# A change to a kernel

A Trainium2 kernel in raw Bass for eight cores. Each change is traced through the code before it is run; then its result is given, and at the end why.

## The inputs

From the reference program:

~~~python
D_MODEL = 1024
BATCH = 1
SEQ = 16384
DEPTH = 1
W_A = 3 * D_MODEL // 2
CONV_K = 3
CHUNK = 128
DH_B = 128
H_B = D_MODEL // DH_B
W_B = H_B * DH_B
D_FF = 4 * D_MODEL
N_PROJ = 3 * W_A + 2 * W_B + 2 * D_MODEL
LN_EPS = 1e-5
ALPHA = (2.0 * DEPTH) ** 0.25
BETA = (8.0 * DEPTH) ** -0.25
OFF_BA = 0
OFF_CA = OFF_BA + W_A
OFF_HA = OFF_CA + W_A
OFF_UB = OFF_HA + W_A
OFF_VB = OFF_UB + W_B
OFF_GA = OFF_VB + W_B
OFF_GB = OFF_GA + D_MODEL
kernel_name = "hybrid_shortconv_gmlp_deepnorm_encoder"
def setup_inputs(seed: int = 0) -> dict:
    key = jax.random.key(seed)
    ks = jax.random.split(key, 20)
    L = DEPTH
    def nrm(k, shape, scale):
        return jax.random.normal(k, shape, jnp.float32) * scale
    return {
        "x": nrm(ks[0], (BATCH, SEQ, D_MODEL), 1.0),
        "w_in": nrm(ks[1], (L, D_MODEL, N_PROJ), D_MODEL ** -0.5),
        "b_gate": nrm(ks[2], (L, 2 * D_MODEL), 0.02),
        "conv_w": nrm(ks[3], (L, CONV_K, W_A), CONV_K ** -0.5),
        "v_norm_g": 1.0 + nrm(ks[4], (L, W_B), 0.02),
        "v_norm_b": nrm(ks[5], (L, W_B), 0.02),
        "w_s": nrm(ks[6], (L, H_B, CHUNK, CHUNK), CHUNK ** -0.5),
        "b_s": 1.0 + nrm(ks[7], (L, H_B, CHUNK), 0.02),
        "w_pa": nrm(ks[8], (L, W_A, D_MODEL), W_A ** -0.5),
        "w_pb": nrm(ks[9], (L, W_B, D_MODEL), W_B ** -0.5),
        "w_o": nrm(ks[10], (L, D_MODEL, D_MODEL), BETA * D_MODEL ** -0.5),
        "ln1_g": 1.0 + nrm(ks[11], (L, D_MODEL), 0.02),
        "ln1_b": nrm(ks[12], (L, D_MODEL), 0.02),
        "w_ff1": nrm(ks[13], (L, D_MODEL, D_FF), BETA * D_MODEL ** -0.5),
        "w_ff2": nrm(ks[14], (L, D_FF, D_MODEL), BETA * D_FF ** -0.5),
        "ln2_g": 1.0 + nrm(ks[15], (L, D_MODEL), 0.02),
        "ln2_b": nrm(ks[16], (L, D_MODEL), 0.02),
    }
~~~

## The kernel

This version passes the check below. Parts that the changes do not touch are left out, as marked.

~~~python
import numpy as np
import concourse.bass as bass
import concourse.mybir as mybir
from concourse.bass_utils import run_bass_kernel_spmd
from contextlib import ExitStack
F32 = mybir.dt.float32
BF16 = mybir.dt.bfloat16
AF = mybir.ActivationFunctionType
ALU = mybir.AluOpType
NCORES = 8
D = 1024
SEQ = 16384
TOK = SEQ // NCORES
T = 1024
ST = TOK // T
W_A = 1536
D_FF = 4096
OFF_BA, OFF_CA, OFF_HA, OFF_UB, OFF_VB, OFF_GA, OFF_GB = 0, 1536, 3072, 4608, 5632, 6656, 7680
LN_EPS = 1e-5
ALPHA = float(2.0 ** 0.25)
NS = 8
TW = 1040
TH = T + 2
THIRD = TH // 3
N_WARM = 10
CV_CW0, CV_CW1, CV_CW2, CV_BGA, CV_BGB, CV_VG, CV_VB = 0, 12, 24, 36, 44, 52, 60
NCV = 84
PIECES = tuple((k, 1) for k in range(8))
W_PIECES = (tuple((k, 1) for k in range(8)), ((0, 1), (1, 1), (2, 1), (3, 1), (4, 2), (6, 2)))
F2_ORDER = ("M5", "M3", "M2", "M6", "M4", "M1", "M7")
F2_PLAIN = {"M2": 0, "M5": 1}
F2_PLACE = {"M3": 0, "M4": 1, "M1": 2, "M6": 3, "M7": 4}
F2_BY_CHUNK = ("M5", "M3", "M2", "M6", "M4")
def weight_blocks():
    blocks = []
    def add(name, k0, nk, cols):
        blocks.append((name, k0, nk, cols))
        return len(blocks) - 1
    p = {"A": [None] * 6, "U": [None] * 4, "YZ": [], "F1": [], "F2": []}
    def add_a(g):
        ch = ((OFF_CA + g * 256, 256), (OFF_HA + g * 256, 256))
        lo = add("w_in", 0, 4, ch)
        hi = add("w_in", 4, 4, ch)
        p["A"][g] = (lo, hi, add("w_in", 0, 8, ((OFF_BA + g * 256, 256),)))
    def add_u(g):
        p["U"][g] = add("w_in", 0, 8, ((OFF_UB + g * 256, 256),))
    for g in range(5):
        add_a(g)
    add_u(0)
    add_u(1)
    add_a(5)
    add_u(2)
    add_u(3)
    for g in range(4):
        c = ((g * 256, 256),)
        p["YZ"].append((
            add("w_pa", 0, 6, c),
            add("w_pa", 6, 6, c),
            add("w_in", 0, 8, ((OFF_GA + g * 256, 256),)),
            add("w_pb", 0, 8, c),
            add("w_in", 0, 8, ((OFF_GB + g * 256, 256),)),
        ))
    p["F1"] = [add("w_ff1", 0, 8, ((g * 256, 256),)) for g in range(16)]
    p["F2"] = [[add("w2q" if m in F2_PLAIN else "scratch", q * 4, 4, ((0, 512),)) for q in range(4)] for m in F2_ORDER]
    return blocks, p
W_BLOCKS, W_PLAN = weight_blocks()
NBLK = len(W_BLOCKS)
NWB = W_PLAN["F2"][0][0]
BY_SP = [name == "scratch" for name, _, _, _ in W_BLOCKS]
OPENED = (0, 1, 3, 4)
def third_no(st, ca, i):
    return (24 if st else 0) + (ca - (0 if st else 4)) * 3 + i
def ab_no(st, ca, half):
    return (st * 12 + ca) * 2 + half
def y_no(st, oc, name, half):
    at = ("ya", "ga", "yb", "gb").index(name)
    return st * 64 + oc * 8 + (half * 4 + at if oc == 7 else at * 2 + half)
def gate_no(st, oc, name, half):
    at = ("ga", "gb").index(name)
    return st * 32 + oc * 4 + (half * 2 + at if oc == 7 else at * 2 + half)
def f1_no(st, fc, half):
    return st * 64 + (half * 16 + fc if fc < 16 else 32 + (fc - 16) * 2 + half)
V_SLOTS = {(5, 0): 0, (5, 2): 1, (6, 0): 2, (6, 1): 3, (6, 2): 4, (7, 0): 5, (7, 1): 6, (7, 2): 7}
V_AT = {tt: at for at, tt in V_SLOTS.items()}
def side_bank(st, at):
    ca, slot = at
    return 2 * ((third_no(st, ca, 2) + 1) % 2) if slot == 2 else 4
def side_steps(st, ca, slot):
    if st and 1 <= ca <= 4 and slot == 2:
        yield "tail", ca - 1, 0
    if (ca, slot) in V_SLOTS:
        yield "v", V_SLOTS[ca, slot], 0
    if st == 0 and (ca, slot) == (6, 3):
        yield "cc", 0, 0
    if (ca, slot) == (7, 3):
        yield "wide", 1, 0
    if ca >= 8:
        yield "su", 2 * (ca - 8) + slot // 2, slot % 2
def a_steps(st):
    for ca in range(0 if st else 4, 12):
        for i in range(3):
            yield "third", ca, i
            if i:
                yield from side_steps(st, ca, i - 1)
        yield "conv", ca, 0
        yield from side_steps(st, ca, 2)
        for half in range(2):
            yield "b", ca, half
        yield from side_steps(st, ca, 3)
Y_ORDER = [(name, half) for name in ("ya", "ga", "yb", "gb") for half in range(2)]
Y_ORDER_END = [(name, half) for half in range(2) for name in ("ya", "ga", "yb", "gb")]
def y_steps():
    for oc in range(8):
        for name, half in (Y_ORDER_END if oc == 7 else Y_ORDER):
            yield oc, name, half
O_EARLY = ((), (("mid", 0),), (("xbf", 0), ("mid", 1)), (("xbf", 1), ("mid", 2)), (("xbf", 2), ("mid", 3)),
           (("xbf", 3),), (("mid", 4),), (("xbf", 4), ("mid", 5)))
O_LATE = {0: (("xbf", 5), ("mid", 6)), 3: (("xbf", 6), ("mid", 7)), 6: (("xbf", 7),)}
def f1_steps():
    for half in range(2):
        for fc in range(16):
            yield fc, half
    for fc in range(16, 32):
        for half in range(2):
            yield fc, half
F2_BANK = {"M5": 0, "M3": 4, "M2": 0, "M6": 4, "M4": 0, "M1": 4, "M7": 4}
F2_INTO = {
    "M5": ((0, 1, 1, True), (0, 0, -1, True)),
    "M3": ((0, 1, 1, False),),
    "M2": ((1, 0, 1, True), (1, 1, -1, True)),
    "M6": ((1, 1, 1, False),),
    "M4": ((1, 0, 1, False), (0, 0, 1, False)),
    "M1": ((1, 1, 1, False),),
    "M7": ((0, 0, 1, False),),
}
N_INTO = 4 * sum(len(v) for v in F2_INTO.values())
def into_done(st, m, t):
    n = st * N_INTO
    for other in F2_ORDER[:F2_ORDER.index(m)]:
        n += 4 * len(F2_INTO[other])
    if st == ST - 1 and (m == "M7" or (m, t) == ("M1", 3)):
        n += 1
    return n + (t + 1) * len(F2_INTO[m])
def m_no(st, m, t):
    return st * 28 + F2_ORDER.index(m) * 4 + t
PRE_A = {5: 0, 7: 1, 9: 2, 11: 3}
PRE_Y = {1: 4, 2: 5, 3: 6, 4: 7, 5: 8, 6: 9}
PRE_F = {9: 10, 17: 11, 25: 12, 33: 13, 41: 14, 49: 15}
N_EARLY = 10
def pre_buffer(k):
    if k % 2:
        return 1, k // 2
    return (0, k // 2) if k < N_EARLY else (2, (k - N_EARLY) // 2)
AFF_AT = {12 + 3 * tt: tt for tt in range(8)}
def agg_no(st, tt):
    return st * 8 + (tt - 4 if tt >= 4 else tt + 4)
END_DVE = (5, 7, 1, 2, 3)
END_POOL = (4, 6, 0)
END_ACT = (4, 5, 6, 7, 1, 0, 2, 3)
O_FIRST = (2, 3, 0, 1, 4, 5, 6, 7)
O_SECOND = (2, 3, 4, 5, 6, 7, 0, 1)
O_BANKS = (3, 4, 5, 0, 3, 4, 6, 7)
O_HALO_BANKS = (2, 2, 1, 2)
SCALE_AT = {0: 1, 1: 2, 3: 3, 2: 4}
def block_uses():
    uses = {}
    for g, (lo, hi, b) in enumerate(W_PLAN["A"]):
        uses[lo] = uses[hi] = ("ch", g, 0)
        uses[b] = ("b", g, 0)
    for g, u in enumerate(W_PLAN["U"]):
        uses[u] = ("u", g, 0)
    for g, ids in enumerate(W_PLAN["YZ"]):
        for i, name in zip(ids, ("ya", "ya", "ga", "yb", "gb")):
            uses[i] = (name, g, 0)
    for g, i in enumerate(W_PLAN["F1"]):
        uses[i] = ("f1", g, 0)
    for n, ids in enumerate(W_PLAN["F2"]):
        for q, i in enumerate(ids):
            uses[i] = ("f2", n, q)
    return uses
USES = block_uses()
def build_program():
    nc = bass.Bass("TRN2", target_bir_lowering=False)
    x_d = nc.dram_tensor("x", [TOK, D], F32, kind="ExternalInput").ap()
    xh_d = nc.dram_tensor("xhT", [128, ST * 16], F32, kind="ExternalInput").ap()
    xT_d = nc.dram_tensor("xT", [ST * 1024, T], F32, kind="ExternalInput").ap()
    w0_d = nc.dram_tensor("wfirst", [2 * 1024, 512], F32, kind="ExternalInput").ap()
    wb_d = nc.dram_tensor("wblk", [NWB * 128, 2048], F32, kind="ExternalInput").ap()
    w2_d = nc.dram_tensor("w2q", [16 * 128, 2048], F32, kind="ExternalInput").ap()
    sc_d = nc.dram_tensor("scratch", [5 * 4 * 128, 2048], BF16, kind="Internal").ap()
    wg_d = nc.dram_tensor("wbig", [2 * 128, 8192], F32, kind="ExternalInput").ap()
    cv_d = nc.dram_tensor("colvecs", [128, NCV], F32, kind="ExternalInput").ap()
    wsT_d = nc.dram_tensor("wsT", [128, 1024], F32, kind="ExternalInput").ap()
    bs_d = nc.dram_tensor("bsrow", [1, 1024], F32, kind="ExternalInput").ap()
    g2_d = nc.dram_tensor("ln2g", [1, 1024], F32, kind="ExternalInput").ap()
    b2_d = nc.dram_tensor("ln2b", [1, 1024], F32, kind="ExternalInput").ap()
    g1_d = nc.dram_tensor("ln1g", [1, 1024], F32, kind="ExternalInput").ap()
    b1_d = nc.dram_tensor("ln1b", [1, 1024], F32, kind="ExternalInput").ap()
    y_d = nc.dram_tensor("y", [TOK, D], F32, kind="ExternalOutput").ap()
    with ExitStack() as es:
        def sb(name, shape, dt):
            return es.enter_context(nc.sbuf_tensor(name, shape, dt))
        def sem(name):
            return es.enter_context(nc.semaphore(name))
        def sems(name, n):
            return [sem(f"{name}{i}") for i in range(n)]
        regP = sb("regP", [128, 32768], BF16)
        regQ = sb("regQ", [128, 8192], F32)
        regR = sb("regR", [128, 8, TW], BF16)
        ring = sb("ring", [128, NS, 2048], BF16)
        bigW = sb("bigW", [128, 8, 1024], BF16)
        t4 = [sb(f"t4_{i}", [128, 1032], F32) for i in range(5)]
        t2 = [sb(f"t2_{i}", [128, 512], F32) for i in range(4)]
# ... lines 214 to 217 left out
        ones = sb("ones", [128, 128], F32)
        xhf = sb("xhf", [128, ST * 16], F32)
        hy = sb("hy", [128, 4, 4], F32)
        colv = sb("colv", [128, NCV], F32)
# ... lines 222 to 226 left out
        ps = es.enter_context(nc.psum_tensor("ps", [128, 8, 512], F32))
# ... lines 228 to 268 left out
        a_neg, a_sq, a_relu, a_root, a_u = sem("a_neg"), sem("a_sq"), sem("a_relu"), sem("a_root"), sem("a_u")
# ... lines 270 to 277 left out
        def landed(i):
            return 16 * sum(1 for j in range(i % NS, i + 1, NS) if j not in OPENED and BY_SP[j % NBLK] == BY_SP[i % NBLK])
        def block(st, b):
            i = st * NBLK + b
            nk, ncol = W_BLOCKS[b][2], sum(n for _, n in W_BLOCKS[b][3])
            return ring[:, i % NS, 0:nk * ncol].rearrange("p (k n) -> p k n", k=nk)
# ... lines 284 to 299 left out
        with nc.Block() as block_:
            @block_.tensor
            def _(e):
                def group(bank, pairs, done=None, n=512, o=0):
                    for k, (l, r) in enumerate(pairs):
                        i = e.matmul(ps[:, bank, o:o + n], lhsT=l, rhs=r, start=k == 0, stop=k == len(pairs) - 1)
                    if done is not None:
                        i.then_inc(done, 1)
                def slot_ready(st, b):
                    i = st * NBLK + b
                    if i not in OPENED:
                        e.wait_ge((l_fslot if BY_SP[b] else l_slot)[i % NS], landed(i))
                def opening():
                    first = [[ring[:, 3 * s + i, :].rearrange("p (k n) -> p k n", k=4) for i in range(2)] for s in range(2)]
                    def part(s, gi, kc, start, stop):
                        j, half, kind = gi // 4, gi // 2 % 2, gi % 2
                        return e.matmul(ps[:, gi, :], lhsT=first[s][kc // 4][:, kc % 4, kind * 256 + j * 128:kind * 256 + (j + 1) * 128],
                                        rhs=xT[:, kc, half * 512:(half + 1) * 512], start=start, stop=stop)
                    def halo(ca, n):
                        kind, kc, j = n // 8, n % 8, ca % 2
                        return e.matmul(ps[:, O_HALO_BANKS[ca], 2 * kind:2 * kind + 2],
                                        lhsT=first[ca // 2][kc // 4][:, kc % 4, kind * 256 + j * 128:kind * 256 + (j + 1) * 128],
                                        rhs=xT[:, kc, T:TH], start=kc == 0, stop=kc == 7)
# ... lines 323 to 387 left out
                    for k in range(8):
                        ca, half, bank = k // 2, k % 2, O_BANKS[k]
                        WB = block(0, W_PLAN["A"][ca // 2][2])
# ... lines 391 to 413 left out
                def stage_a(st):
                    for kind, a, b in a_steps(st):
                        if kind == "third":
# ... lines 417 to 429 left out
                            for p in range(2):
                                if t in (0, 1):
                                    e.wait_ge(*((d_a, 4), (a_hy, 3), (a_hy, 4), (d_a, 5))[2 * t + p])
                                elif t in (24, 25):
                                    e.wait_ge(d_f2, into_done(0, "M4", bank + p))
                                elif i == 0 and ca - 1 in (5, 6, 7):
                                    e.wait_ge(a_gv, st * 8 + V_SLOTS[ca - 1, 2] + 1)
                                elif i == 0 and ca - 1 >= 8:
                                    e.wait_ge((d_m, a_gu)[p], st * 16 + 4 * (ca - 1 - 8) + 3)
                                else:
                                    e.wait_ge((a_c, d_ch)[p], t - 1)
                                group(bank + p, [((lo if kc < 4 else hi)[:, kc % 4, p * 256 + j * 128:p * 256 + (j + 1) * 128], xT[:, kc, i * THIRD:(i + 1) * THIRD]) for kc in range(8)],
                                      pe_ch, THIRD)
                        elif kind == "b":
                            ca, half = a, b
                            ib = W_PLAN["A"][ca // 2][2]
                            W = block(st, ib)
                            if ca % 2 == 0 and half == 0:
                                slot_ready(st, ib)
                            if st and ca == 0:
                                e.wait_ge(d_f2, into_done(0, "M7", 2 + half))
                            else:
                                e.wait_ge(d_a, ab_no(st, ca, half) - 1)
                            group(6 + half, [(W[:, kc, (ca % 2) * 128:(ca % 2 + 1) * 128], xT[:, kc, half * 512:(half + 1) * 512]) for kc in range(8)], pe_b)
                        elif kind == "v":
                            tt = a
                            ts = slice(tt * 128, (tt + 1) * 128)
                            bank = side_bank(st, V_AT[tt])
                            if V_AT[tt][1] == 2:
                                e.wait_ge(a_c, third_no(st, V_AT[tt][0], 2))
                                e.wait_ge(d_ch, third_no(st, V_AT[tt][0], 2))
                            elif tt == 0:
                                e.wait_ge(l_wide, 32 * st + 16)
                                if st:
                                    e.wait_ge(d_f2, into_done(0, "M7", 1))
                                else:
                                    e.wait_ge(d_a, 6)
                            elif st == 0 and tt == 5:
                                e.wait_ge(d_cc, 8)
                            else:
                                e.wait_ge(a_gv, st * 8 + tt)
                            for kc in range(8):
                                for c in range(2):
                                    i = e.matmul(ps[:, bank + c, :], lhsT=xT[:, kc, ts], rhs=bigW[:, kc, c * 512:(c + 1) * 512], start=kc == 0, stop=kc == 7)
                            i.then_inc(pe_v, 1)
                        elif kind == "cc":
                            e.wait_ge(p_mem, 3)
                            e.wait_ge(l_wsf, 16)
                            e.wait_ge(a_gv, 5)
                            for h in range(8):
                                i = e.matmul(ps[:, 4 + h // 4, (h % 4) * 128:(h % 4 + 1) * 128], lhsT=ones[:], rhs=wsf[:, h * 128:(h + 1) * 128], start=True, stop=True)
                            i.then_inc(pe_cc, 1)
                        elif kind == "su":
                            h, half = a, b
                            n = st * 16 + h * 2 + half
                            U = block(st, W_PLAN["U"][h // 2])
                            at = (8 + h // 2, h % 2 * 2 + half)
                            bank = side_bank(st, at)
                            if (h, half) == (0, 0):
                                e.wait_ge(l_ws, 16)
                                e.wait_ge(a_gv, st * 8 + 8)
                            elif at[1] == 2:
                                e.wait_ge(a_c, third_no(st, at[0], 2))
                                e.wait_ge(d_ch, third_no(st, at[0], 2))
                            else:
                                e.wait_ge(d_m, n - (at[1] == 3))
                            if h == 0:
                                e.wait_ge(a_vn, st * 8 + half * 4 + 4)
                            for c in range(4):
                                i = e.matmul(ps[:, bank, c * 128:(c + 1) * 128], lhsT=vn_sb[:, half * 4 + c, h * 128:(h + 1) * 128], rhs=wsTb[:, h, :], start=True, stop=True)
                            i.then_inc(pe_s, 1)
                            if h % 2 == 0 and half == 0:
                                slot_ready(st, W_PLAN["U"][h // 2])
                            if (h, half) != (0, 0) and at[1] != 2:
                                e.wait_ge(a_gu, n - (at[1] == 3))
                            group(bank + 1, [(U[:, kc, (h % 2) * 128:(h % 2 + 1) * 128], xT[:, kc, half * 512:(half + 1) * 512]) for kc in range(8)], pe_u)
                def stage_y(st):
                    for oc, name, half in y_steps():
                        ids = W_PLAN["YZ"][oc // 2]
                        js = slice((oc % 2) * 128, (oc % 2 + 1) * 128)
                        hs = slice(half * 512, (half + 1) * 512)
                        bank = 2 * ("ya", "ga", "yb", "gb").index(name) + half
                        fresh = oc % 2 == 0 and half == 0
                        if name == "ya":
                            if oc == 0:
                                e.wait_ge(d_a, ab_no(st, 11, half) + 1)
                                e.wait_ge((d_m, a_gu)[half], st * 16 + 15)
                            else:
                                e.wait_ge(d_gate, gate_no(st, oc - 1, "ga", half) + 1)
                            if fresh:
                                slot_ready(st, ids[0])
                                slot_ready(st, ids[1])
                            p0, p1 = block(st, ids[0]), block(st, ids[1])
                            group(bank, [((p0 if k < 6 else p1)[:, k % 6, js], a_sb[:, k, hs]) for k in range(12)], pe_y)
                        elif name == "yb":
                            if oc == 0:
                                e.wait_ge(d_bb, st * 16 + 15 + half)
                                e.wait_ge(*((d_m, st * 16 + 16), (a_gu, st * 16 + 16))[half])
                            else:
                                e.wait_ge(d_gate, gate_no(st, oc - 1, "gb", half) + 1)
                            if fresh:
                                slot_ready(st, ids[3])
                            W = block(st, ids[3])
                            group(bank, [(W[:, k, js], bb_sb[:, k, hs]) for k in range(8)], pe_y)
                        else:
                            if oc == 0 and name == "ga":
                                e.wait_ge(*((a_c, third_no(st, 11, 2) + 1), (d_ch, third_no(st, 11, 2) + 1))[half])
                            elif oc == 0:
                                e.wait_ge(d_a, ab_no(st, 11, half) + 1)
                            else:
                                e.wait_ge(a_sig, gate_no(st, oc - 1, name, half) + 1)
                            ig = ids[2 if name == "ga" else 4]
                            if fresh:
                                slot_ready(st, ig)
                            W = block(st, ig)
                            group(bank, [(W[:, k, js], xT[:, k, hs]) for k in range(8)], pe_y)
                def stage_o(st):
                    e.wait_ge(l_wide, 32 * st + 32)
                    for tt in range(8):
                        ts = slice(tt * 128, (tt + 1) * 128)
                        bank = 2 * (tt % 4)
                        if tt % 4 == 0:
                            e.wait_ge(d_z, st * 16 + 15 + tt // 4)
                        if tt in (0, 2):
                            e.wait_ge(d_gate, gate_no(st, 7, ("ga", "gb")[tt // 2], 1) + 1)
                        elif tt in (1, 3):
                            e.wait_ge(a_sig, gate_no(st, 7, ("ga", "gb")[tt // 2], 1) + 1)
                        else:
                            e.wait_ge(d_o, st * 8 + tt - 3)
                        for kc in range(8):
                            for c in range(2):
                                i = e.matmul(ps[:, bank + c, :], lhsT=z_sb[:, kc, ts], rhs=bigW[:, kc, c * 512:(c + 1) * 512], start=kc == 0, stop=kc == 7)
                        i.then_inc(pe_o, 1)
                def stage_f1(st):
                    for fc, half in f1_steps():
                        n = f1_no(0, fc, half)
                        ib = W_PLAN["F1"][fc // 2]
                        W = block(st, ib)
                        if fc == 0:
                            for tt in range(half * 4, half * 4 + 4):
                                e.wait_ge(l_x1T[tt], 16 * st + 16)
                        if fc % 2 == 0 and half == 0:
                            slot_ready(st, ib)
                        if n < 8:
                            e.wait_ge(d_o, st * 8 + 4 + n // 2 + 1)
                        else:
                            e.wait_ge(a_relu, st * 64 + n - 7)
                        group(n % 8, [(W[:, kc, (fc % 2) * 128:(fc % 2 + 1) * 128], x1T[:, kc, half * 512:(half + 1) * 512]) for kc in range(8)], pe_f1)
                def stage_f2(st):
                    for g, m in enumerate(F2_ORDER):
                        left = {"M5": xs, "M3": hid[:, 0:16, 0:512], "M2": xs, "M6": hid[:, 0:16, 512:1024],
                                "M4": hid[:, 16:32, 512:1024], "M1": hid[:, 0:16, 0:512], "M7": hid[:, 16:32, 0:512]}[m]
                        onto = m in ("M6", "M7")
                        def operands_ready(q):
                            slot_ready(st, W_PLAN["F2"][g][q])
                            if m in ("M5", "M2", "M6"):
                                e.wait_ge(d_x, st * 20 + {"M5": 0, "M2": 4, "M6": 8}[m] + q + 1)
                            elif q == 0 and m == "M3":
                                e.wait_ge(d_hid, st * 64 + 64)
                            elif q == 0 and m in ("M1", "M7"):
                                e.wait_ge(d_x, st * 20 + {"M7": 16, "M1": 20}[m])
                        def bank_ready(t):
                            if m in ("M5", "M3"):
                                e.wait_ge(a_relu, st * 64 + 56 + F2_BANK[m] + t + 1)
                            else:
                                e.wait_ge(d_f2, into_done(st, {"M2": "M5", "M6": "M3", "M4": "M2", "M1": "M6", "M7": "M1"}[m], t))
                        def product(q, t, k, bank, c=0, n=512):
                            W = block(st, W_PLAN["F2"][g][q])
                            return e.matmul(ps[:, bank, 0:n], lhsT=left[:, 4 * q + k, t * 128:(t + 1) * 128], rhs=W[:, k, c:c + n],
                                            start=q == 0 and k == 0 and not onto, stop=q == 3 and k == 3, skip_group_check=onto)
                        if m in F2_BY_CHUNK:
                            for q in range(4):
                                operands_ready(q)
                                for t in range(4):
                                    if q == 0:
                                        bank_ready(t)
                                    for k in range(4):
                                        i = product(q, t, k, F2_BANK[m] + t)
                                    if q == 3:
                                        i.then_inc(pe_f2, 1)
                                if q < 3:
                                    i.then_inc(pe_fq, 1)
                            continue
                        for t in range(4):
                            bank_ready(t)
                            split = st == ST - 1 and t == 3
                            if split and m == "M1":
                                e.wait_ge(d_f2, into_done(st, "M4", 3))
                            for c, n, bank in ((0, 256, 3), (256, 256, 7)) if split else ((0, 512, F2_BANK[m] + t),):
                                for q in range(4):
                                    if t == 0:
                                        operands_ready(q)
                                    for k in range(4):
                                        i = product(q, t, k, bank, c, n)
                                    if t == 3 and q < 3 and (c or not split):
                                        i.then_inc(pe_fq, 1)
                                if m == "M7" or not split or c:
                                    i.then_inc(pe_f2, 1)
                opening()
                for st in range(ST):
                    stage_a(st)
                    stage_y(st)
                    stage_o(st)
                    stage_f1(st)
                    stage_f2(st)
            @block_.scalar
            def _(e):
                def scale(ca, hc, cv):
                    e.activation(out=cv[:, 0:1024], in_=hc[:, 1:1025], func=AF.Identity, scale=colv[:, CV_CW1 + ca:CV_CW1 + ca + 1]).then_inc(a_scale, 1)
                def edge(hc):
                    e.activation(out=hc[:, 0:1], in_=hc[:, 1026:1027], func=AF.Copy).then_inc(a_edge, 1)
                def place_halo(st):
                    e.activation(out=xT[:, :, T:TH], in_=xhf[:, st * 16:(st + 1) * 16].rearrange("p (k n) -> p k n", k=8), func=AF.Copy).then_inc(a_xh, 1)
                def opening():
                    e.wait_ge(d_zero, 1)
                    e.activation(out=junk2[:], in_=regP[:, 0:8], func=AF.Copy)
                    for i in range(2):
                        e.wait_ge(l_sw[i], 16)
                        e.activation(out=ring[:, 0, i * 512:i * 512 + 256], in_=sw[:, i * 512:i * 512 + 256], func=AF.Copy).then_inc(a_cast, 1)
                    e.wait_ge(l_xh, 16)
                    place_halo(0)
                    for s in range(2):
                        for gi in (0, 2, 4, 6):
                            j, half = gi // 4, gi // 2 % 2
                            e.wait_ge((pe_o1, pe_o2)[s], gi + 1)
                            e.activation(out=hcs[2 * s + j][:, 1 + half * 512:513 + half * 512], in_=ps[:, gi, :], func=AF.Copy).then_inc(a_spill, 1)
                    e.wait_ge(l_cv, 16)
                    def halo_copy(ca):
                        e.wait_ge(pe_oh, ca + 1)
                        e.activation(out=hy[:, ca, :], in_=ps[:, O_HALO_BANKS[ca], 0:4], func=AF.Copy).then_inc(a_hy, 1)
                    def opened_edge(ca):
                        e.wait_ge(d_halo, ca + 1)
                        edge(hcs[ca])
                    e.wait_ge(p_mul, 2)
                    scale(0, hcs[0], cvs[0])
                    e.wait_ge(p_mul, 4)
                    scale(1, hcs[1], cvs[1])
                    halo_copy(0)
                    opened_edge(0)
                    halo_copy(1)
                    opened_edge(1)
                    e.wait_ge(p_mul, 7)
                    scale(3, hcs[3], cvs[3])
                    halo_copy(2)
                    opened_edge(2)
                    e.wait_ge(p_mul, 8)
                    scale(2, hcs[2], cvs[2])
                    halo_copy(3)
                    opened_edge(3)
                def norm(st, tt):
                    e.wait_ge(p_v, 3 * (st * 8 + tt) + 3)
                    e.activation(out=vn_sb[:, tt, :], in_=rq[tt], func=AF.Identity, scale=stat[tt][:, 15:16], bias=stat[tt][:, 21:22]).then_inc(a_vn, 1)
                def stage_a(st):
                    for kind, a, b in a_steps(st):
                        if kind == "third":
                            ca, i = a, b
                            t = third_no(st, ca, i)
                            hc = t4[ca % 2]
                            e.wait_ge(pe_ch, 2 * t + 1)
                            if i == 0:
                                e.wait_ge(d_tap, 2 * (st * 12 + ca) - (6 if (st, ca) in ((0, 4), (0, 5)) else 2))
                            e.activation(out=hc[:, 1 + i * THIRD:1 + (i + 1) * THIRD], in_=ps[:, 2 * (t % 2), 0:THIRD], func=AF.Copy).then_inc(a_c, 1)
                        elif kind == "conv":
                            ca = a
                            e.wait_ge(d_ch, third_no(st, ca, 2) + 1)
                            edge(t4[ca % 2])
                            if st and ca == 0:
                                e.wait_ge(d_aff, 8)
                            elif (st, ca) == (0, 4):
                                e.wait_ge(d_tap, 2 * 2 + 2)
                            elif (st, ca) == (0, 5):
                                e.wait_ge(d_tap, 2 * 3 + 2)
                            elif st and ca == 1:
                                e.wait_ge(d_a, ab_no(0, 11, 1) + 1)
                            else:
                                e.wait_ge(d_a, ab_no(st, ca - 2, 1) + 1)
                            scale(ca, t4[ca % 2], t4[2 + ca % 2])
                        elif kind == "v":
                            tt = a
                            e.wait_ge(pe_v, st * 8 + tt + 1)
                            if st:
                                e.wait_ge(l_y[tt], 16)
                            elif tt < 4:
                                e.wait_ge(p_mul, 8)
                            elif tt < 6:
                                e.wait_ge(d_a, 8)
                            else:
                                e.wait_ge(d_cc, 8)
                            e.activation(out=rq[tt].rearrange("p (a b) -> p a b", a=2), in_=ps[:, side_bank(st, V_AT[tt]):side_bank(st, V_AT[tt]) + 2, :], func=AF.Gelu_apprx_tanh).then_inc(a_gv, 1)
                            if tt:
                                norm(st, tt - 1)
                        elif kind == "su":
                            h, half = a, b
                            n = st * 16 + h * 2 + half
                            if n == st * 16:
                                norm(st, 7)
                            e.wait_ge(pe_u, n + 1)
                            if n % 16 >= 2:
                                e.wait_ge(d_bb, n - 1)
                            elif st:
                                e.wait_ge(d_hid, 64)
                            e.activation(out=t2[2 * (n % 2)][:], in_=ps[:, side_bank(st, (8 + h // 2, h % 2 * 2 + half)) + 1, :], func=AF.Gelu_apprx_tanh).then_inc(a_gu, 1)
                def stage_y(st):
                    for oc, name, half in y_steps():
                        if name in ("ya", "yb"):
                            continue
                        at = ("ga", "gb").index(name)
                        bank = 2 + 4 * at + half
                        e.wait_ge(pe_y, y_no(st, oc, name, half) + 1)
                        if oc == 0:
                            e.wait_ge(d_bb, st * 16 + 16)
                        else:
                            e.wait_ge(d_z, st * 16 + (oc - 1) * 2 + half + 1)
                        e.activation(out=t2[2 * at + half][:], in_=ps[:, bank, :], func=AF.Sigmoid,
                                     bias=colv[:, (CV_BGA, CV_BGB)[at] + oc:(CV_BGA, CV_BGB)[at] + oc + 1]).then_inc(a_sig, 1)
                def stage_o(st):
                    if st == 0:
                        e.wait_ge(l_sc[0], 32 * 5)
                    for tt in range(8):
                        e.wait_ge(d_o, st * 8 + tt + 1)
                        e.activation(out=st1[tt][:, 1:2], in_=st1[tt][:, 0:1], func=AF.Copy, scale=-1.0 / D).then_inc(a_neg, 1)
                        e.wait_ge(a_neg, st * 8 + tt + 1)
                        e.activation(out=junk, in_=rq[tt], func=AF.Square, bias=st1[tt][:, 1:2], accum_out=st1[tt][:, 2:3]).then_inc(a_sq, 1)
                def stage_f1(st):
                    for fc, half in f1_steps():
                        n = f1_no(st, fc, half)
                        e.wait_ge(pe_f1, n + 1)
                        if n % 64 < 4:
                            e.wait_ge(d_z, st * 16 + 16)
                        else:
                            e.wait_ge(d_hid, n - 3)
                        e.activation(out=t2[n % 4][:], in_=ps[:, n % 8, :], func=AF.Relu).then_inc(a_relu, 1)
                opening()
                for st in range(ST):
                    stage_a(st)
                    stage_y(st)
                    stage_o(st)
                    stage_f1(st)
                    if st + 1 < ST:
                        place_halo(st + 1)
                    else:
                        for tt in END_ACT:
                            if tt in END_POOL:
                                e.wait_ge(p_m, END_POOL.index(tt) + 1)
                                e.activation(out=rq[tt], in_=rq[tt], func=AF.Identity, scale=st2[tt][:, 21:22], bias=st2[tt][:, 22:23]).then_inc(a_u, 1)
                            else:
                                e.wait_ge(d_agg, agg_no(st, tt) + 1)
                                e.activation(out=st2[tt][:, 20:21], in_=st2[tt][:, 19:20], func=AF.Sqrt, bias=chalf[:, 1:2]).then_inc(a_root, 1)
            @block_.vector
            def _(e):
                def taps(ca, hc, cv, n):
                    e.scalar_tensor_tensor(out=cv[:, 0:1024], in0=hc[:, 0:1024], scalar=colv[:, CV_CW0 + ca:CV_CW0 + ca + 1], in1=cv[:, 0:1024], op0=ALU.mult, op1=ALU.add).then_inc(d_tap, 1)
                    e.wait_ge(d_tap, 2 * n + 1)
                    e.scalar_tensor_tensor(out=cv[:, 0:1024], in0=hc[:, 2:1026], scalar=colv[:, CV_CW2 + ca:CV_CW2 + ca + 1], in1=cv[:, 0:1024], op0=ALU.mult, op1=ALU.add).then_inc(d_tap, 1)
                def a_out(st, ca, half, bank, cv):
                    n = ab_no(st, ca, half)
                    e.wait_ge(pe_b, n + 1)
                    e.wait_ge(d_tap, 2 * (st * 12 + ca) + 2)
                    e.tensor_tensor(out=a_sb[:, ca, half * 512:(half + 1) * 512], in0=ps[:, bank, :], in1=cv[:, half * 512:(half + 1) * 512], op=ALU.mult).then_inc(d_a, 1)
                def opening():
                    e.memset(regP[:, 0:512], 0.0).then_inc(d_zero, 1)
                    for i in range(2):
                        e.wait_ge(l_sw[i], 16)
                        e.tensor_copy(out=ring[:, 0, i * 512 + 256:(i + 1) * 512], in_=sw[:, i * 512 + 256:(i + 1) * 512]).then_inc(d_cast, 1)
                    for s in range(2):
                        for gi in (1, 3, 5, 7):
# ... lines 796 to 810 left out
                    def halo_mul(ca):
                        e.wait_ge(a_hy, ca + 1)
                        e.tensor_tensor(out=hcs[ca][:, 1025:1027], in0=hy[:, ca, 0:2], in1=hy[:, ca, 2:4], op=ALU.mult).then_inc(d_halo, 1)
                    def opened_taps(ca):
                        e.wait_ge(a_scale, SCALE_AT[ca])
                        e.wait_ge(a_edge, ca + 1)
                        taps(ca, hcs[ca], cvs[ca], ca)
# ... lines 818 to 833 left out
                def norm2(st, tt):
                    ending = st == ST - 1
                    n = 8 + END_DVE.index(tt) if ending else agg_no(st, tt)
                    e.wait_ge(d_agg, agg_no(st, tt) + 1)
# ... lines 838 to 849 left out
                def form_operands(k):
                    at, earlier = pre_buffer(k)
                    b, c = raw[at], summed[at]
                    e.wait_ge(l_raw[at], 16 * earlier + 16)
                    e.tensor_tensor(out=c[:, 0, :], in0=b[:, 0, :], in1=b[:, 1, :], op=ALU.add).then_inc(d_pre, 1)
                    e.tensor_tensor(out=c[:, 1:3, :], in0=b[:, 0:2, :], in1=b[:, 2:4, :], op=ALU.add).then_inc(d_pre, 1)
                    e.wait_ge(d_pre, 4 * k + 2)
                    e.tensor_tensor(out=b[:, 2, :], in0=b[:, 2, :], in1=b[:, 1, :], op=ALU.subtract).then_inc(d_pre, 1)
                    e.tensor_tensor(out=b[:, 3, :], in0=b[:, 3, :], in1=b[:, 0, :], op=ALU.subtract).then_inc(d_pre, 1)
# ... lines 859 to 942 left out
                def stage_o(st):
                    for tt in range(8):
                        ln1(st, O_EARLY[tt])
                        r3 = rq[tt].rearrange("p (a b) -> p a b", a=2)
                        bank = 2 * (tt % 4)
                        e.wait_ge(l_x[tt], 16 * st + 16)
                        e.wait_ge(pe_o, st * 8 + tt + 1)
                        e.scalar_tensor_tensor(out=r3, in0=r3, scalar=ALPHA, in1=ps[:, bank:bank + 2, :], op0=ALU.mult, op1=ALU.add, accum_out=st1[tt][:, 0:1]).then_inc(d_o, 1)
# ... lines 951 to 970 left out
                def stage_f2(st):
                    ending = st == ST - 1
                    def into(m, t, c=0, w=512, more=0):
                        e.wait_ge(pe_f2, m_no(st, m, t) + 1 + (more if m == "M7" else 0))
                        for j, (rows, col, sign, first) in enumerate(F2_INTO[m]):
                            tt = 4 * rows + t
# ... lines 977 to 986 left out
                    def stats(tt, col, done, c=0, w=512, o=0):
                        e.wait_ge(d_f2, done)
                        e.bn_stats(out=st2[tt][:, o:o + 6], in_=rq[tt][:, col * 512 + c:col * 512 + c + w]).then_inc(d_st2, 1)
                    for t in range(4):
                        into("M5", t)
                    e.wait_ge(d_hid, st * 64 + 64)
                    for k in (0, 4, 8, 12):
# ... lines 994 to 997 left out
                    for t in range(4):
                        stats(t, 1, into("M3", t), o=6)
                    for k in (0, 4, 8, 12):
                        e.tensor_tensor(out=hid[:, 16 + k:20 + k, 0:512], in0=hid[:, 16 + k:20 + k, 0:512], in1=hid[:, 16 + k:20 + k, 512:1024], op=ALU.subtract).then_inc(d_x, 1)
                    for t in range(4):
                        into("M2", t)
                    for k in (0, 4, 8, 12):
                        e.tensor_tensor(out=hid[:, k:k + 4, 0:512], in0=hid[:, k:k + 4, 0:512], in1=hid[:, 16 + k:20 + k, 512:1024], op=ALU.add).then_inc(d_x, 1)
                    for t in range(4):
                        into("M6", t)
                    for t in range(4):
                        stats(4 + t, 0, into("M4", t) - 1)
                    def aggregate(tt, n, o=12):
                        e.wait_ge(d_st2, st * 16 + n)
                        e.bn_aggr(out=st2[tt][:, 18:20], in_=st2[tt][:, 0:o]).then_inc(d_agg, 1)
                        if not ending or tt in END_POOL:
                            e.wait_ge(d_agg, agg_no(st, tt) + 1)
                            e.tensor_scalar(out=st2[tt][:, 20:21], in0=st2[tt][:, 19:20], scalar1=LN_EPS, scalar2=None, op0=ALU.add).then_inc(d_eps, 1)
                    for t in range(4):
                        if ending and t == 3:
                            into("M1", 3, 0, 256)
                            stats(7, 1, into("M1", 3, 256, 256), o=6)
                        else:
                            stats(4 + t, 1, into("M1", t), o=6)
                        aggregate(4 + t, 9 + t)
                        if ending and 4 + t in END_DVE:
                            norm2(st, 4 + t)
                    for t in range(3 if ending else 4):
                        stats(t, 0, into("M7", t))
                        aggregate(t, 13 + t)
                        if not ending:
# ... lines 1029 to 1031 left out
                    if ending:
                        stats(3, 0, into("M7", 3, 0, 256), 0, 256)
                        stats(3, 0, into("M7", 3, 256, 256, 1), 256, 256, 12)
                        aggregate(3, 17, 18)
                    if ending:
# ... lines 1037 to 1046 left out
                opening()
                for st in range(ST):
                    stage_a(st)
                    stage_y(st)
# ... lines 1051 to 1054 left out
            def _(e):
                def load_first(s, c):
                    k0, n = W_PIECES[s][c]
                    o = (k0 % 4) * 512
                    r0 = s * 1024 + k0 * 128
                    e.dma_start(out=ring[:, 3 * s + k0 // 4, o:o + n * 512], in_=w0_d[r0:r0 + n * 128, :].rearrange("(p k) n -> p (k n)", k=n)).then_inc(l_w0[s][c], 16)
                def load_xT(st, kc):
                    r0 = st * 1024 + kc * 128
                    e.dma_start(out=xT[:, kc, 0:T], in_=xT_d[r0:r0 + 128, :]).then_inc(l_xT[kc], 16)
                def load_block(i):
                    if i >= ST * NBLK or BY_SP[i % NBLK]:
                        return
                    nk, ncol = W_BLOCKS[i % NBLK][2], sum(n for _, n in W_BLOCKS[i % NBLK][3])
# ... lines 1068 to 1076 left out
                def load_wide(k):
                    e.dma_start(out=bigW[:].rearrange("p k n -> p (k n)"), in_=wg_d[k * 128:(k + 1) * 128, :]).then_inc(l_wide, 16)
                def load_raw(k):
                    if k > 15:
                        return
                    at, earlier = pre_buffer(k)
                    if earlier:
                        e.wait_ge(l_sc[at], 32 * earlier)
                    elif at == 2:
                        e.wait_ge(d_a, ab_no(0, 11, 1) + 1)
                    e.dma_start(out=raw[at], in_=w2_d[k * 128:(k + 1) * 128, :].rearrange("p (s n) -> p s n", s=4)).then_inc(l_raw[at], 16)
# ... lines 1088 to 1115 left out
                def stage_a(st):
                    o = st * NBLK + NS
                    for kind, a, b in a_steps(st):
# ... lines 1119 to 1121 left out
                        elif kind == "b" and b == 1:
                            if a % 2:
                                load_block(o + W_PLAN["A"][a // 2][2])
                            if st and a == 0:
                                e.wait_ge(pe_f2, m_no(st - 1, "M2", 3) + 1)
                                load_wide(0)
                            if st == 0 and PRE_A.get(a, 0):
# ... lines 1129 to 1144 left out
                def stage_y(st):
                    o = st * NBLK + NS
                    for oc, name, half in y_steps():
                        if oc % 2 and half:
                            pa0, pa1, ga, pb, gb = W_PLAN["YZ"][oc // 2]
                            if name == "ya":
                                load_block(o + pa0)
                                load_block(o + pa1)
                            else:
                                load_block(o + {"ga": ga, "yb": pb, "gb": gb}[name])
                        if st == 0 and (name, half) == ("ga", 1) and oc in PRE_Y:
                            load_raw(PRE_Y[oc] + 1)
                def root1(st, ops):
                    for what, tt in ops:
                        if what == "mid":
                            s1 = st1[tt]
                            e.wait_ge(d_var, st * 8 + tt + 1)
                            e.tensor_tensor(out=s1[:, 4:5], in0=s1[:, 3:4], in1=chalf[:, 0:1], op=ALU.pow).then_inc(p_ln1, 1)
                def stage_o(st):
                    for tt in range(8):
                        root1(st, O_EARLY[tt])
                def stage_f1(st):
                    o = st * NBLK + NS
                    for fc, half in f1_steps():
                        root1(st, O_LATE.get(f1_no(0, fc, half), ()))
                        if fc % 2 and half:
                            load_block(o + W_PLAN["F1"][fc // 2])
                        if st == 0 and f1_no(0, fc, half) in PRE_F:
                            load_raw(PRE_F[f1_no(0, fc, half)] + 1)
                def stage_f2(st):
                    o = st * NBLK + NS
                    if st + 1 < ST:
                        e.wait_ge(pe_f1, st * 64 + 64)
                        for kc in range(8):
                            load_xT(st + 1, kc)
                    for b in W_PLAN["F2"][F2_ORDER.index("M2")]:
                        load_block(st * NBLK + b)
                    def root2(tt, n):
                        e.wait_ge(d_eps, n + 1)
                        e.tensor_tensor(out=st2[tt][:, 21:22], in0=st2[tt][:, 20:21], in1=chalf[:, 0:1], op=ALU.pow).then_inc(p_ln2, 1)
                    if st + 1 < ST:
                        for tt in range(4, 8):
                            root2(tt, agg_no(st, tt))
# ... lines 1188 to 1203 left out
                opening()
                for st in range(ST):
                    stage_a(st)
                    stage_y(st)
# ... lines 1208 to 1211 left out
            def _(e):
                def store(st, tt, c=0, n=1024):
                    r0 = st * T + tt * 128
                    return e.dma_start(out=y_d[r0:r0 + 128, c:c + n], in_=rq[tt][:, c:c + n])
# ... lines 1216 to 1223 left out
                def store_operands(k):
                    at, _ = pre_buffer(k)
                    cols = slice(k % 4 * 512, k % 4 * 512 + 512)
                    e.wait_ge(d_pre, 4 * k + 4)
                    e.dma_start(out=sc_by_part[:, 0:2, k // 4, cols], in_=raw[at][:, 2:4]).then_inc(l_sc[at], 16)
                    e.dma_start(out=sc_by_part[:, 2:5, k // 4, cols], in_=summed[at]).then_inc(l_sc[at], 16)
                for st in range(ST):
                    for kind, a, b in a_steps(st):
                        if kind == "tail":
# ... lines 1233 to 1260 left out
                    for g, m in enumerate(F2_ORDER):
                        for q in range(4) if m in F2_PLACE else ():
# ... lines 1263 to 1265 left out
                            e.dma_start(out=ring[:, i % NS, :], in_=sc_d[r0:r0 + 128, :]).then_inc(l_fslot[i % NS], 16)
                    if st + 1 < ST:
                        for tt in range(4, 8):
                            e.wait_ge(d_n2, agg_no(st, tt) + 1)
# ... lines 1270 to 1283 left out
_NC_CACHE = {}
def _pieces(m, pieces):
    n = m.shape[1]
    return np.concatenate([m[k0 * 128:(k0 + c) * 128].reshape(c, 128, n).transpose(1, 0, 2).reshape(c * 128, n) for k0, c in pieces], axis=0)
def _host_layout(x, conv_w, b_gate, v_norm_g, v_norm_b, w_s, b_s, ln1_g, ln1_b):
# ... lines 1289 to 1303 left out
    for c in range(NCORES):
        xc = np.ascontiguousarray(xs[c * TOK:(c + 1) * TOK])
        rows = []
        halos = []
        for st in range(ST):
            g0 = c * TOK + st * T
            rows.append(_pieces(xpad[g0 + 1:g0 + T + 1].T, PIECES))
# ... lines 1311 to 1313 left out
def _block_layout(mats):
    wblk = np.zeros((NWB, 128, 2048), np.float32)
    for i, (name, k0, nk, cols) in enumerate(W_BLOCKS[:NWB]):
        rows = mats[name][k0 * 128:(k0 + nk) * 128]
        sub = np.concatenate([rows[:, c:c + n] for c, n in cols], axis=1)
        flat = sub.reshape(nk, 128, -1).transpose(1, 0, 2).reshape(128, -1)
        wblk[i, :, 0:flat.shape[1]] = flat
    return wblk.reshape(NWB * 128, 2048)
def _quarters(w):
    q = w.reshape(2, 16, 128, 2, 512)
    return np.stack([q[0, :, :, 0], q[1, :, :, 1], q[0, :, :, 1], q[1, :, :, 0]], axis=2).reshape(16 * 128, 2048)
def _wide_layout(w):
    return w.reshape(8, 128, 1024).transpose(1, 0, 2).reshape(128, 8192)
# ... lines 1327 to 1354 left out
~~~

## The check

Each version is built for the chip and then run in the instruction-level simulator with its race detector on. The run must end, and the outputs must be finite and agree with the reference within bounds. A version can fail by a data race, a semaphore race, a deadlock, NaN or inf, wrong values, a read of memory that it has not written, or a refusal by the build. The simulator fills memory that was never written with NaN and refuses most reads of bytes that still belong to an earlier tile.

## Change 1, to the kernel above

~~~diff
--- before.py
+++ after.py
@@ -30,7 +30,7 @@
 F2_ORDER = ("M5", "M3", "M2", "M6", "M4", "M1", "M7")
 F2_PLAIN = {"M2": 0, "M5": 1}
 F2_PLACE = {"M3": 0, "M4": 1, "M1": 2, "M6": 3, "M7": 4}
-F2_BY_CHUNK = ("M5", "M3", "M2", "M6", "M4")
+F2_BY_CHUNK = ()
 def weight_blocks():
     blocks = []
     def add(name, k0, nk, cols):
~~~

### Trace

1. The diff has one hunk: `F2_BY_CHUNK` becomes an empty tuple. Among the printed lines its only reader is `if m in F2_BY_CHUNK:` in the TensorE `stage_f2`. M5, M3, M2, M6 and M4 therefore move to the token-outer loop. This touches the ring slots of the F2 blocks, PSUM banks 0 to 7, `pe_f2`, `pe_fq`, and the places of the waits on `d_x`, `d_hid`, `a_relu` and `d_f2`.

2. Does the first supertile, st=0, still count correctly? `ST = 2048 // 1024 = 2`, so `split = st == ST - 1 and t == 3` is false throughout st=0. M5 takes t=0 with bank 0, calls `operands_ready` for q=0..3, and issues 16 matmuls. Then t=1, 2 and 3 use banks 1, 2 and 3. Each t increments `pe_f2` once, giving 4 per product, as `m_no` assumes. `pe_fq` rises at t=3 for q=0, 1, 2, giving 3 per product, the same total as in the chunk loop. It rises later, after the last read of each slot. The counts close for st=0.

3. Can the later release of slots deadlock? M5 needs four blocks at once and M3 the next four, which fit `NS = 8`. M5 can finish before any M2 block must land, and M3 uses the other slots. Of TensorE, DVE's `into("M5", 0)` needs only `pe_f2` from M5 t=0. The printed lines show no cycle, though the body of `freed` is not printed.

4. In st=1, what does t=3 do? `split` is true for every product, not only M1 and M7. The line `for c, n, bank in ((0, 256, 3), (256, 256, 7)) if split` sends columns 0..255 to bank 3 and 256..511 to bank 7. Each half occupies `ps[:, bank, 0:n]`, columns 0..255 of its bank. `if m == "M7" or not split or c` keeps one `pe_f2` increment for products other than M7, so counting alone stops nothing.

5. M5 at st=1, t=3: `bank_ready(3)` waits `a_relu >= 64 + 56 + 0 + 3 + 1 = 124`. Bank 7 last held F1 group n=63, read by the Relu that brings `a_relu` to 128. Is that read ordered before M5's new write to bank 7? The direct wait does not cover it. `operands_ready` also waits for `d_x`, whose M5 increments lie in the unprinted part of DVE's `stage_f1`, so an indirect order is possible. This one remains undecided.

6. M3 at st=1: `F2_BANK["M3"] = 4`, and the passing loop kept it in banks 4 to 7, apart from M5's 0 to 3. Now its t=3 first half writes bank 3 with `start=True`. Its waits are `a_relu >= 64 + 56 + 4 + 3 + 1 = 128`, `d_hid >= 128` at q=0, and `slot_ready`. The else branch with `d_f2` is skipped for M3.

7. Who still uses bank 3? M5's t=3 product left its first half there. DVE's `into("M5", 3)` waits on `pe_f2` for that product and reads the result afterwards. The exact bank expression in `into` is not printed, but M5's result has no other home than banks 3 and 7, and M3 t=3 overwrites both. Its `d_f2` increment is consumed by M2's `bank_ready`, issued after M3 on TensorE.

8. Could another M3 wait order that read? `d_hid` reaches 128 by the end of the F1 work, which M5's `into` neither raises nor precedes. `l_fslot` comes from the SP scratch loads into slots last used by F1; the printed lines tie no M3 load to M5's `into`. TensorE has 48 M3 matmuls before t=3, which is time and not a semaphore. DVE meanwhile has two operations per M5 tile. Nothing printed orders the DVE read of bank 3 and the M3 write. The Trainium skill's PSUM page says the hardware does not arbitrate a TensorE write against a VectorE access in one bank and quadrant, and requires a semaphore guard by bank.

9. Remaining places: M2 at st=1, t=3 also writes banks 3 and 7 with `start=True`, while M6 has `start` false and is meant to accumulate onto M3. M3's t=3 partial in bank 7 is overwritten before M6 arrives. Moreover DVE's plain `into("M5", t)` uses the default `c=0, w=512`, while no single bank holds 512 valid columns. Wrong numbers for tokens of the last tiles would follow even with a lucky order.

10. Ranking: st=0 completes as before. In st=1 the certain unordered pair is M3's t=3 write to bank 3 against DVE's M5 read; the possible bank 7 conflict with Relu comes slightly earlier and is of the same kind. Wrong values lie behind them, visible only at the final comparison. The forecast is a data race in PSUM.

Verdict before the run: it fails with a data race (chance of passing: 2 in 100).

### Result

The version failed with a data race.

~~~text
PsumBankConflict: PSUM bank conflict (core 0): PE WRITE(ps) and the earlier Activation READ(ps) both use PSUM bank 7, partitions 0-31, and nothing orders them: the earlier instruction is Activation instruction #413 and engine PE is only synchronized with Activation instructions through #412.
Prior Instruction I-7655 : ACT Activation out=[dt.float32@t2_3_set:[[512, 128], [1, 512]]] in=[dt.float32@ps_set+3584:[[4096, 128], [1, 512]], 0, 1, 0] func=ActivationFunctionType.Relu  update:S[a_relu]++1
Current Instruction I-6013 :  PE Matmult out=[dt.float32@ps_set+3584:[[4096, 128], [1, 256]]] in=[dt.bfloat16@ring_set+256:[[16384, 128], [1, 256]], dt.bfloat16@bigW_set+384:[[8192, 128], [1, 128]]] start_tensor_calc=True stop_tensor_calc=False tile_size=(128, 128) tile_position=(0, 0) 
~~~

## Trying a fix

The PE write of 256 columns is M5's second half at st=1, t=3: `bigW_set+384` is token tile 3 of `xs`, and `ring_set+256` is c=256. Bank 7 was last read by Activation instruction #413, the Relu of F1 group 63, which brings `a_relu` to 128. `bank_ready(3)` waits only for 64 + 56 + 0 + 3 + 1 = 124, which covers bank 3; PE is ordered through #412. Emptying `F2_BY_CHUNK` sent M5 into the loop where `split` tests only `st` and `t`. Step 5 left this pair undecided. M3, M2, M6 and M4 are misplaced likewise, while `into` reads M5 to M6 as whole tiles. A repair that leaves `into` reading M5 to M6 as whole tiles must keep each of them in its own bank. Restricting `split` to M1 and M7 mends all five; a longer wait would leave the wrong banks.

~~~diff
--- before.py
+++ after.py
@@ -613,5 +613,5 @@
                         for t in range(4):
                             bank_ready(t)
-                            split = st == ST - 1 and t == 3
+                            split = st == ST - 1 and t == 3 and m in ("M1", "M7")
                             if split and m == "M1":
                                 e.wait_ge(d_f2, into_done(st, "M4", 3))
~~~

M5 to M4 return to `F2_BANK[m] + t` with 512 columns, matching `bank_ready` and `into`, while the token-outer loop stays. Each product still gives four `pe_f2` and three `pe_fq` increments; each `pe_fq` now follows the last read of its chunk. M1 and M7 are unchanged. The remaining risk is a left-out wait in `freed` or DVE that relied on the earlier release of chunks, but none of the printed waits closes a cycle. Chance of passing: 90 in 100.

The patched version passed the check.

The run confirms that with `split` confined to M1 and M7 the token-outer order passes for all seven products; the patched version was not run on a chip. The patch cures the fault, adds no wait and keeps the change whole. That `into` reads M5 to M6 as whole tiles rests on its default arguments, since its body is left out. No other printed place needs mending. One count given before the run was wrong: M7 at st=1 gives five `pe_f2` increments, not four, because `m == "M7"` lets both halves of t=3 increment. This is as before the change, and `into` with `more=1` waits for the fifth.

## Why change 1 failed

The rule, from the Trainium skill's PSUM page, is that two engines in one bank and quadrant need an order, so a write must wait for the last reader of the bank it enters.

Before the change M5 never entered M1's and M7's loop, and its t=3 stayed in bank 3, where its wait sufficed. M1's split is protected by the `d_f2` wait on M4's t=3 for bank 3 and by `bank_ready` for bank 7.

A chip is exposed too: the page measures collisions as an error with wrong data, though whether these accesses would overlap is not run.

The trace in hindsight. Step 4 found the misplaced split, and step 5 found the pair that was reported. Both recount correctly.

Step 5 left it undecided because M5's `d_x` lines are left out. The message closes that doubt: an order through #412, the Relu that brings `a_relu` to 127, goes beyond the direct wait for 124, but it stops one short of the last Relu.

Step 10 ranks the wrong pair first: it calls "M3's t=3 write to bank 3" the certain one and leaves the bank 7 conflict only "possible"; the run stopped on bank 7, in M5.

The M3 race and step 9's overwritten partials were not reached by any run, and the bank that `into` reads is not printed. The patched version has neither, since M3 at t=3 stays in bank 7 and M2 in bank 3.

To carry over. When a constant routes more products into a loop with a special last-tile case, check which banks that case writes for each new product, and whether that product's wait covers the last reader of every such bank.
